# A change to a kernel

A Trainium2 kernel in raw Bass. Each change is traced through the code before it is run; then its result is given, and at the end why.

## The inputs

From the reference program:

~~~python
D_MODEL = 1024
BATCH = 1
SEQ = 2048
DEPTH = 1
DEC_BATCH = 8
DEC_SEQ = 4
PAST_LEN = 16384
PAGE_SIZE = 128
M_HEADS = 4
M_QK_DIM = 64
M_V_DIM = 128
M_WIDTH = M_HEADS * M_V_DIM
M_CHUNK = 128
FORGET_BIAS = 3.0
A_HEADS = 8
A_KV_HEADS = 2
A_GROUP = A_HEADS // A_KV_HEADS
A_HEAD_DIM = 64
A_WIDTH = A_HEADS * A_HEAD_DIM
WINDOW = 128
ROPE_THETA = 10000.0
D_FF = 2816
CONV_W = 3
EPS = 1e-6
SPLIT_SIZES = (M_HEADS * M_QK_DIM, M_HEADS * M_QK_DIM, M_WIDTH, M_WIDTH, M_HEADS, M_HEADS,
               A_WIDTH, A_KV_HEADS * A_HEAD_DIM, A_KV_HEADS * A_HEAD_DIM, 2 * D_MODEL)
D_IN_PROJ = sum(SPLIT_SIZES)
kernel_name = "hybrid_mlstm_swa_convffn_step"
F32 = jnp.float32
_drawn_inputs = setup_inputs
def setup_inputs(seed: int = 0) -> dict:
    key = jax.random.key(seed)
    ks = jax.random.split(key, 24)
    nrm = jax.random.normal
    D = D_MODEL
    return {
        "x_prompt": nrm(ks[0], (BATCH, SEQ, D), F32),
        "x_sample": nrm(ks[1], (DEC_BATCH, DEC_SEQ, D), F32),
        "state_mlstm_C": 0.5 * nrm(ks[2], (DEPTH, DEC_BATCH, M_HEADS, M_QK_DIM, M_V_DIM), F32),
        "state_mlstm_n": 0.5 * nrm(ks[3], (DEPTH, DEC_BATCH, M_HEADS, M_QK_DIM), F32),
        "state_mlstm_m": nrm(ks[4], (DEPTH, DEC_BATCH, M_HEADS), F32),
        "cache_swa_k": nrm(ks[5], (DEPTH, DEC_BATCH, WINDOW, A_KV_HEADS, A_HEAD_DIM), F32),
        "cache_swa_v": nrm(ks[6], (DEPTH, DEC_BATCH, WINDOW, A_KV_HEADS, A_HEAD_DIM), F32),
        "state_ffn_conv": nrm(ks[7], (DEPTH, DEC_BATCH, CONV_W - 1, 2 * D_FF), F32),
        "g_mix": 1.0 + 0.05 * nrm(ks[8], (DEPTH, D), F32),
        "w_in": nrm(ks[9], (DEPTH, D, D_IN_PROJ), F32) * D ** -0.5,
        "b_igate": 0.1 * nrm(ks[10], (DEPTH, M_HEADS), F32),
        "b_fgate": FORGET_BIAS + 0.5 * nrm(ks[11], (DEPTH, M_HEADS), F32),
        "g_mhead": 1.0 + 0.05 * nrm(ks[12], (DEPTH, M_HEADS, M_V_DIM), F32),
        "a_sinks": 0.5 * nrm(ks[13], (DEPTH, A_KV_HEADS, A_GROUP), F32),
        "w_a": nrm(ks[14], (DEPTH, M_WIDTH, D), F32) * M_WIDTH ** -0.5,
        "w_b": nrm(ks[15], (DEPTH, A_WIDTH, D), F32) * A_WIDTH ** -0.5,
        "w_out": nrm(ks[16], (DEPTH, D, D), F32) * D ** -0.5,
        "g_ffn": 1.0 + 0.05 * nrm(ks[17], (DEPTH, D), F32),
        "w_up": nrm(ks[18], (DEPTH, D, 2 * D_FF), F32) * D ** -0.5,
        "w_conv": nrm(ks[19], (DEPTH, CONV_W, 2 * D_FF), F32) * CONV_W ** -0.5,
        "b_conv": 0.02 * nrm(ks[20], (DEPTH, 2 * D_FF), F32),
        "w_down": nrm(ks[21], (DEPTH, D_FF, D), F32) * D_FF ** -0.5,
        "g_final": 1.0 + 0.05 * nrm(ks[22], (D,), F32),
    }
def setup_inputs(seed=0):
    import zlib
    import numpy as np
    out = dict(_drawn_inputs(seed))
    spreads = {}
    factors = {'g_mhead': 3.567, 'a_sinks': 122.508, 'b_conv': 3.761}
    for name, (base, spread) in spreads.items():
        noise = np.random.default_rng([zlib.crc32(name.encode()), seed]).standard_normal(out[name].shape)
        drawn = base * np.exp(spread * noise) if base else spread * noise
        out[name] = __import__('jax').numpy.asarray(drawn.astype(out[name].dtype))
    for name, factor in factors.items():
        out[name] = (out[name] * factor).astype(out[name].dtype)
    return out
~~~

## The kernel

This version passes the check below. Parts that the changes do not touch are left out, as marked.

~~~python
import math
from contextlib import ExitStack
import concourse.bass as bass
from concourse import mybir
F32 = mybir.dt.float32
F32R = mybir.dt.float32r
ALU = mybir.AluOpType
ACT = mybir.ActivationFunctionType
AX = mybir.AxisListType
P = 128
D = 1024
KT = D // P
# ... lines 13 to 22 left out
FT = FF // P
# ... lines 24 to 67 left out
def project_phase(nc, a, scratch, ctx, ev, sb, pb, next_ev):
    def wait(engine, name, count):
        if not (isinstance(count, int) and count <= 0):
            engine.wait_ge(ev(name), count)
# ... lines 72 to 74 left out
    low, high = scratch["low"], scratch["high"]
# ... lines 76 to 79 left out
    raw = [k8(low[:, 2112 * i:2112 * i + 2112]) for i in range(WRAWS)]
# ... lines 81 to 92 left out
    xs, blank = sb("a_xs", [P, KT, SAMP]), low[:, 6400:6625]
    sout = [low[:, 6400:6528], low[:, 6528:6656], high[:, 9232:9360], sb("a_sout", [P, 66])[:]]
    samp_ps = pb("a_samp", [P, 512])
    G = GROUP_A
    slot = lambda n: n if n < G else (n - 1) % G
# ... lines 98 to 112 left out
    def _(sp):
# ... lines 114 to 118 left out
        def weights(j):
# ... lines 120 to 122 left out
            wait(sp, "w_lo", j - WRAWS + 1)
# ... lines 124 to 131 left out
        def rows_out(n):
            wait(sp, "pp_read", last_of(n))
            done = next_ev("last_rows") if n == N - 1 else ev(f"row_out{slot(n)}")
            sp.dma_start(prs[CHUNK_AT[n]], out[slot(n)][:]).then_inc(done, 16)
        def weights_again(j):
            _, c0, w = PIECES[j]
            sp.wait_ge(ev("w_lo"), NP)
# ... lines 139 to 146 left out
        def ahead():
# ... lines 148 to 150 left out
            sp.dma_start(low[:, 0:KT * TB].rearrange("p (k t) -> p k t", k=KT), xns[:, :, 0:TB]).then_inc(next_ev("gx_in"), 16)
            for u in range(GRAWS):
                at = KT * TB + KT * P * u
                sp.dma_start(k8(low[:, at:at + KT * P]), a["w_mix"][:, :, C_MO + P * u:C_MO + P * u + P]
# ... lines 155 to 189 left out
        for q in range(G):
            sp.wait_ge(ev(f"row_out{q}"), 16 * len([n for n in range(N - 1) if n != SAMPLE and slot(n) == q]))
        sp.wait_ge(ev("samp_out"), 16 * (8 + 4 * len(ROWS)))
    @block.tensor
    def _(pe):
# ... lines 195 to 225 left out
        for i, (n, c0, w, pieces) in enumerate(order):
            wait(pe, "pp_read", i - 3)
            for x, t, ready in ((xh, wh, (("w_hi", pieces), ("x_hi", n + 1))), (xl, wh, (("x_lo", n + 1),)), (xh, wl, (("w_lo", pieces),))):
                for name, count in ready:
                    wait(pe, name, count)
                for k in range(KT):
                    mm = pe.matmul(pp[i % 4][:, 0:w], x[slot(n)][:, k, :], t[:, k, c0:c0 + w],
                                   start=(k == 0 and t is wh and x is xh), stop=(k == KT - 1 and t is wl))
            mm.then_inc(ev("proj"), 1)
            norm_sum(sum_at.get(i, N))
            norm_rows(rows_at.get(i, N))
# ... lines 237 to 239 left out
    def _(act):
# ... lines 241 to 246 left out
        def x_high(n):
# ... lines 248 to 254 left out
            act.activation(xh[slot(n)][:], xn[n % 2][:], ACT.Copy).then_inc(ev("x_hi"), 1)
# ... lines 256 to 269 left out
        for i, (n, c0, w, pieces) in enumerate(order):
# ... lines 271 to 279 left out
            if c0 == 0:
                wait(act, f"row_out{slot(n)}", 16 * use(n))
            act.activation(out[slot(n)][:, c0:c0 + w], pp[i % 4][:, 0:w], ACT.Copy).then_inc(ev("pp_read"), 1)
# ... lines 283 to 288 left out
    def _(dve):
        def reduce(n):
# ... lines 291 to 294 left out
            dve.tensor_reduce(ssum[:], xsq[:].rearrange("p k t -> p t k"), AX.X, ALU.add).then_inc(ev("ssum_ready"), 1)
        def variance(n):
# ... lines 297 to 300 left out
            dve.tensor_scalar(rvar[:], pst[:, 0:1], 1.0 / D, EPS, ALU.mult, ALU.add).then_inc(ev("rvar_ready"), 1)
# ... lines 302 to 310 left out
        def x_low(n):
# ... lines 312 to 318 left out
            dve.tensor_tensor(xl[slot(n)][:], xn[n % 2][:], xh[slot(n)][:].bitcast(F32), ALU.subtract).then_inc(ev("x_lo"), 1)
        def w_low(j):
# ... lines 321 to 324 left out
            dve.tensor_tensor(wl[:, :, c0:c0 + w], raw[j % WRAWS][:, :, 0:w], wh[:, :, c0:c0 + w].bitcast(F32), ALU.subtract
                              ).then_inc(ev("w_lo"), 1)
# ... lines 327 to 373 left out
SPANS = 5
TB = (SEQ + SAMP) // SPANS
MO = 4
SGN = MO + 2 * KT
GUNITS = SPANS * SGN
# ... lines 379 to 394 left out
def mixer_phase(nc, a, scratch, ctx, ev, sb, pb, next_ev):
    def wait(engine, name, count):
        if not (isinstance(count, int) and count <= 0):
            engine.wait_ge(ev(name), count)
# ... lines 399 to 402 left out
    low, high = scratch["low"], scratch["high"]
# ... lines 404 to 467 left out
    raw = [low[:, KT * TB + KT * P * i:KT * TB + KT * P * i + KT * P] for i in range(GRAWS)]
    wh = [sb(f"gwh{i}", [P, KT * P], F32R) for i in range(GWS)]
    wl = [sb(f"gwl{i}", [P, KT * P], F32R) for i in range(GWS)]
    xs = low[:, 0:KT * TB]
# ... lines 472 to 502 left out
    def _(sp):
# ... lines 504 to 547 left out
        def units(n, k):
            for u, h in PLACES[n][k]:
# ... lines 550 to 553 left out
                if u % SGN == 4 and u // SGN + 1 < SPANS:
# ... lines 555 to 643 left out
    def unit_act(act, u):
        wait(act, "gmm", 2 * (u + 1))
        wait(act, f"sg_out{u % 2}", 16 * (u // 2))
        if u >= GUNITS - 2:
            wait(act, "gx_lo", KT * SPANS)
# ... lines 649 to 717 left out
    def gates_dve(dve):
        dve.wait_ge(ev("gz_in"), 48)
        dve.tensor_tensor(gz[:], gz[:], bc(small_b[:, None, :], [P, N, 8]), ALU.add).then_inc(ev("gz_ready"), 1)
# ... lines 721 to 754 left out
    def pool_qk(pool, n, q):
# ... lines 756 to 760 left out
        pool.tensor_tensor(ak[q][:].rearrange("p a b -> p (a b)"), rc[:, 512:640], rs[:, 512:640], ALU.add
                           ).then_inc(ev("ak_ready"), 1)
        for g in range(KVH):
            half_of = lambda t: t[:, 256 * g:256 * g + 256].rearrange("p (j d) -> p j d", j=AG)
            ins = pool.tensor_tensor(aq[q][:, :, g, :], half_of(rc), half_of(rs), ALU.add)
# ... lines 766 to 820 left out
    def run_dve_states(dve):
        dve.wait_ge(ev("lastv_ready"), 1)
        for c in range(CHUNKS):
# ... lines 824 to 826 left out
            dve.tensor_tensor(m0all[:, c + 1, :], mlall[:, c, :], lastv[:, 1, c, :], ALU.add).then_inc(ev("m0_step"), 1)
# ... lines 828 to 960 left out
    def mix_dve_max(dve, n, q, mask="mask_s"):
        wait(dve, "a_done", n)
        wait(dve, "dx_ready", n - 1)
        dve.tensor_tensor(am[:], p3[:].rearrange("p (h s) -> p h s", h=MH), bc(K(mask)[:, None, :], [P, MH, P]), ALU.add
# ... lines 965 to 977 left out
    def mix_dve_mask(dve, n, q):
        dve.wait_ge(ev(f"mr_in{q}"), 16 * ((n - S + 1) // 2))
        dve.tensor_tensor(decays[q][:], decays[q][:], bc(K("mask_t")[:, None, :], [P, MH, P]), ALU.add
# ... lines 981 to 991 left out
    def mix_dve_last(dve, n, q):
# ... lines 993 to 1000 left out
        dve.tensor_tensor(m0[:], m0[:], P_LAST[:, 0:4], ALU.add).then_inc(ev("m_ready"), 1)
    def mix_dve_sm(dve, n, q, i):
# ... lines 1003 to 1005 left out
        dve.scalar_tensor_tensor(sm[i][:], p45[:].rearrange("p a (b c) -> p (a b) c", b=2), SCALE,
                                 bc(band[:, None, :], [P, AG, 256]), ALU.mult, ALU.add).then_inc(ev("sm_ready"), 1)
# ... lines 1008 to 1015 left out
    def mix_dve_pn(dve, n, q, i):
        wait(dve, "p_ready", 2 * n - 1 + i)
        dve.tensor_tensor(sden[i][:], ske[i][:], sum_[i][:], ALU.add).then_inc(ev("sden_ready"), 1)
# ... lines 1019 to 1034 left out
    def mix_dve_h(dve, n, q):
        wait(dve, "intra_done", n)
        wait(dve, "hn_ready", n - 1)
        for e in range(2):
            ins = dve.tensor_tensor(nu[:, e::2, :], inr[:, e::2, :], p67[:, e, 0:2 * DA].rearrange("p (h s) -> p h s", h=2),
                                    ALU.add)
# ... lines 1041 to 1051 left out
    def mix_dve_h2(dve, n, q):
        wait(dve, "hq_ready", n)
        dve.tensor_reduce(hv[:], hq[:], AX.X, ALU.add).then_inc(ev("hv1_ready"), 1)
        wait(dve, "hv1_ready", n)
        dve.tensor_scalar(hv[:], hv[:], 1.0 / DV, EPS, ALU.mult, ALU.add).then_inc(ev("hv2_ready"), 1)
# ... lines 1057 to 1060 left out
    def mix_dve_c(dve, n, q):
        wait(dve, "cup", n - 1)
        wait(dve, "c_ready", n - 1)
        for j in range(2):
            ins = dve.scalar_tensor_tensor(cst8[:, j, :], cst8[:, j, :], decall[:, row_of(n), j:j + 1], p67[:, 0, DA * j:DA * j + DA],
                                           ALU.mult, ALU.add)
# ... lines 1067 to 1179 left out
    def samp_dve_sm(dve):
# ... lines 1181 to 1183 left out
        dve.scalar_tensor_tensor(t, p45[:, :, 0:P + SAMP], SCALE, bc(K("samp")[:, None, :], [P, KVH, P + SAMP]), ALU.mult, ALU.add
# ... lines 1185 to 1200 left out
    def samp_dve_pn(dve):
        t = sm[0][:].rearrange("p a b -> p (a b)")[:, 0:2 * (P + SAMP)].rearrange("p (g c) -> p g c", g=KVH)
        wait(dve, "p_ready", 2 * S - 1)
        dve.tensor_tensor(sden[0][:, 0:KVH], ske[0][:, 0:KVH], sum_[0][:, 0:KVH], ALU.add).then_inc(ev("sden_ready"), 2)
# ... lines 1205 to 1286 left out
    def samp_dve_c(dve, half):
        dve.wait_ge(ev("decs_ready"), 1)
        for b in range(4 * half, 4 * half + 4):
            dve.wait_ge(ev("cup_s"), b + 1)
            for j in range(2):
                ins = dve.scalar_tensor_tensor(cs[:, j, b, :], cs[:, j, b, :], decs[:, SEQS * j + b:SEQS * j + b + 1],
                                               bank_of(b)[:, DA * j:DA * j + DA], ALU.mult, ALU.add)
# ... lines 1294 to 1364 left out
    def _(dve):
# ... lines 1366 to 1390 left out
        dve.tensor_reduce(sinkr[:], sinkj[:], AX.X, ALU.add).then_inc(ev("sinkr_ready"), 1)
# ... lines 1392 to 1533 left out
SPANS = 5
TB = (SEQ + SAMP) // SPANS
MO = 4
SGN = MO + 2 * KT
RAWS = 3
PAIRS = 3
# ... lines 1540 to 1545 left out
QUAD = 512
# ... lines 1547 to 1552 left out
PRODUCTS = (("a11", "b11", 0), ("s2", "t2", 1), ("s3", "t3", 2), ("s1", "t1", 3), ("a12", "b21", 0), ("a22", "t4", 2), ("s4", "b22", 3))
NQ = len(PRODUCTS)
# ... lines 1555 to 1568 left out
def plan():
    units = []
    for b in range(SPANS):
# ... lines 1572 to 1582 left out
AT = {u: v for v, u in enumerate(PLAN)}
C_UNITS = SPANS * 2 * KT
DONE, FIRST, CHUNK = [], [0], []
# ... lines 1586 to 1589 left out
QC = [[FIRST[AT["q", n, j]] for j in range(NQ)] for n in range(FT * PAIRS)]
# ... lines 1591 to 1593 left out
def banks():
    bank, before, count, at = [], [], [0] * 8, 0
    for v, (kind, b, i) in enumerate(PLAN):
# ... lines 1597 to 1601 left out
        elif kind == "down":
# ... lines 1603 to 1605 left out
        before.append([count[m] for m in mine])
# ... lines 1607 to 1612 left out
def split_until(v):
    return min(FIRST[v + 1] + AHEAD_W - (1 if v < C_UNITS else 0), len(CHUNK))
# ... lines 1615 to 1618 left out
def posts():
    out = {}
    for n in range(FT * PAIRS):
        v = behind(n)
        steps = (("c12", "taps1"), ("taps0",), ("product",), ("high",), ("low",))
        if PLAN[v][0] == "down":
            steps = (("c12", "taps1"), ("taps0",), ("product", "high"), ("low",))
# ... lines 1626 to 1635 left out
def ffn_phase(nc, a, scratch, ctx, ev, sb, pb, next_ev):
    def wait(engine, name, count):
        if not (isinstance(count, int) and count <= 0):
            engine.wait_ge(ev(name), count)
    hhs, sgs, xrs, xns, sums = scratch["mixed"], scratch["gates"], scratch["x_res"], scratch["x_norm"], scratch["sums"]
    raw, sgm, heads, gates0, ghd = ahead_of_ffn(scratch)
    low, high = scratch["low"], scratch["high"]
# ... lines 1643 to 1650 left out
    with ExitStack() as early:
# ... lines 1652 to 1654 left out
        xspan = [k8(low[:, 0:KT * TB]), es("f_xspan", [P, KT, TB])]
# ... lines 1656 to 1666 left out
    xres = low[:, 0:KT * W2].rearrange("p (k t) -> p k t", k=KT)
    at = KT * W2
    ones, taps = low[:, at:at + P], low[:, at + P:at + P + 8 * FT].rearrange("p (f c) -> p f c", f=FT)
# ... lines 1670 to 1672 left out
    slot = {"s4": quad(3 * QUAD), "a11": quad(6 * QUAD), "a12": quad(7 * QUAD), "s3": quad(8 * QUAD)}
# ... lines 1674 to 1681 left out
    a22 = [quad(at), quad(4 * QUAD)]
    slot["s1"], slot["s2"] = quad(AHEAD_G), quad(AHEAD_G + QUAD)
    assert at + QUAD <= AHEAD_G and AHEAD_G + 2 * QUAD <= HIGH
    fsq, facc = [nrm[:, WIDE * i:WIDE * i + WIDE] for i in range(2)], nrm[:, 2 * WIDE:4 * WIDE]
    def role(n, name):
        return a22[n % 2] if name == "a22" else slot[name]
    def role_event(n, name):
        if name == "a22":
            return f"in_a22_{n % 2}", 16 * (n // 2 + 1)
        return f"in_{name}", 16 * (n + 1 - (FT if name in ("s1", "s2", "s4") else 0))
# ... lines 1692 to 1716 left out
    def chunk_ready(engine, e):
# ... lines 1718 to 1721 left out
        elif kind == "down":
            d = DOWN_N[v]
            engine.wait_ge(ev(f"d_in{d % 3}"), sum(16 * pieces_of(i) for i in range(d % 3, d + 1, 3)))
        else:
            name = PRODUCTS[i][0]
            if n < FT and name[0] == "s":
                engine.wait_ge(ev("sum_ready"), 4 * n + int(name[1]))
            else:
                engine.wait_ge(ev(role_event(n, name)[0]), role_event(n, name)[1])
# ... lines 1731 to 1744 left out
    def chunk_source(e):
# ... lines 1746 to 1752 left out
        return role(n, PRODUCTS[i][0]), QUAD
    ring_slot = lambda t, e, w=QUAD: t[:, QUAD * (e % RING):QUAD * (e % RING) + w]
    prep_at = {AT["out", SPANS - 1, 1]: (0, 0), AT["out", SPANS - 1, 2]: (0, 1), AT["out", SPANS - 1, 4]: (0, 2), AT["out", SPANS - 1, 5]: (0, 3)}
# ... lines 1756 to 1760 left out
    sums_at = {}
    for _n in range(FT):
        for _j, _which in ((1, (1, 2)), (2, (3,)), (6, (4,))):
            e = QC[_n][_j]
            v = next(v for v in range(len(PLAN)) if split_until(v) > e) - 1
            sums_at.setdefault(v, []).extend((_n, w) for w in _which)
    norm_at = {}
    for _b in range(SPANS):
        _v = AT["branch", _b + 1, 0] if _b + 1 < SPANS else AT["q", 0, 2]
# ... lines 1770 to 1785 left out
    for e in range(len(CHUNK)):
# ... lines 1787 to 1796 left out
        elif n >= FT:
            issue.setdefault(at_unit, []).append(("role", n, PRODUCTS[i][0]))
        else:
            for name in {0: ("a22", "a11"), 2: ("s3",), 4: ("a12",)}.get(i, ()):
                issue.setdefault(at_unit, []).append(("role", n, name))
    store_at = {}
    for v, items in sums_at.items():
        store_at.setdefault(v + 1, []).extend(items)
    @block.sync
    def _(sp):
        def load_unit(v):
            kind, b, i = PLAN[v]
            wait(sp, "w_lo", FIRST[v - RAWS + 1])
# ... lines 1810 to 1815 left out
        def load_down(d):
            wait(sp, "w_lo", FIRST[DOWN_AT[d - 3]] + 1 if d >= 3 else 2 * C_UNITS)
            for x, src in down_pieces(d):
                sp.dma_start(down_raw[d % 3][:, x:x + src.shape[-1]], src).then_inc(ev(f"d_in{d % 3}"), 16)
        def load_role(n, name):
            r = tile_of(n)
            old = n - (2 if name == "a22" else 1)
            j = [x[0] for x in PRODUCTS].index(name)
            if old >= 0:
                wait(sp, "w_lo", QC[old][j] + 1)
            elif name in ("a11", "a12", "s3"):
                wait(sp, "h_lo", KT * SPANS)
            elif n == 1:
                wait(sp, "w_lo", 2 * C_UNITS)
            else:
                wait(sp, "h_lo", KT)
            if n - 1 < FT and n > 0:
                if name == "a11":
                    wait(sp, "sum_ready", 4 * (n - 1) + 3)
                if name == "a12":
                    wait(sp, "sum_ready", 4 * (n - 1) + 4)
            if name[0] == "s":
                wait(sp, f"{name}_out", 16 * min(n, FT))
            halves_of = {"a11": (0, 0), "a12": (0, QUAD), "s3": (1, 0), "a22": (1, QUAD)}
# ... lines 1840 to 1844 left out
            sp.dma_start(role(n, name), src).then_inc(ev(role_event(n, name)[0]), 16)
        def store_sum(n, w):
            sp.wait_ge(ev("sum_ready"), 4 * n + w)
            sp.dma_start(sums[tile_of(n), w - 1], slot[f"s{w}"]).then_inc(ev(f"s{w}_out"), 16)
# ... lines 1849 to 1856 left out
        def gates_in(b, o):
            wait(sp, "mixed_lo", KT * (b - 1) + o + 1)
# ... lines 1859 to 1872 left out
        def stage_in(p, k):
# ... lines 1874 to 1877 left out
            elif k == 0:
# ... lines 1879 to 1882 left out
            elif k == 1 and p > 1:
# ... lines 1884 to 1893 left out
        def xres_in(p):
            if p == 0:
                sp.wait_ge(ev("xn_out"), 32 * SPANS)
            else:
                sp.wait_ge(ev("y_out"), stored(p))
            sp.wait_ge(ev("x1_out"), 32 * SPANS)
# ... lines 1900 to 1904 left out
        for v, (kind, b, i) in enumerate(PLAN):
            for item in issue.get(v, ()):
                if item[0] == "unit":
                    load_unit(item[1])
                elif item[0] == "down":
# ... lines 1910 to 1912 left out
            for n, w in store_at.get(v, ()):
# ... lines 1914 to 1932 left out
            if kind == "out":
                if i == 4:
                    span_out(b, 0)
                if b + 1 < SPANS:
# ... lines 1937 to 1940 left out
            if v == AT["q", 0, 0]:
                span_out(SPANS - 1, 1)
            if v in (AT["q", 1, 2], AT["q", 2, 0]):
                normed_out(SPANS - 1, 0 if v == AT["q", 1, 2] else 1)
# ... lines 1945 to 1964 left out
        for w in range(1, 5):
            sp.wait_ge(ev(f"s{w}_out"), 16 * FT)
    @block.tensor
    def _(pe):
        def product(out, e0, K, xhi, xlo, start=True, stop=True, low=None, at=0):
            cut = lambda t, k: ring_slot(t, e0 + k // 4)[:, P * (k % 4):P * (k % 4) + P]
            for k in range(K):
                if k % 4 == 0:
                    wait(pe, "w_hi", e0 + k // 4 + 1)
                if low:
                    wait(pe, low, at + k + 1)
                for x in (xhi, xlo):
                    pe.matmul(out, cut(wh, k), x(k), start=(start and k == 0 and x is xhi), stop=False, skip_group_check=not start or not stop)
            for k in range(K):
                if k % 4 == 0:
                    wait(pe, "w_lo", e0 + k // 4 + 1)
# ... lines 1981 to 1986 left out
        def final_sum(p):
            w = WIDTH[p]
            wait(pe, "facc_ready", 2 * KT * (p + 1))
            wait(pe, "rt_ready", SPANS)
# ... lines 1991 to 1993 left out
        for v, (kind, b, i) in enumerate(PLAN):
            if kind in ("branch", "down"):
                if kind == "branch" and i == 0 and b > 0:
                    wait(pe, "h_lo", KT * (b + 1))
                for s in range(2):
                    n = BANK[v][s]
                    wait(pe, f"ps_read{n}", BEFORE[v][s])
                    if kind == "branch":
                        product(ps[n][:, 0:TB], FIRST[v] + s, MO, lambda k: hh[:, MO * s + k, :], lambda k: hl[:, MO * s + k, :],
                                low="h_lo" if v == 0 else None, at=MO * s)
# ... lines 2004 to 2010 left out
            elif kind == "out":
                n = BANK[v][0]
                wait(pe, f"ps_read{n}", BEFORE[v][0])
                product(ps[n][:, 0:TB], FIRST[v], KT, lambda k: mh[:, k, :], lambda k: ml[:, k, :],
                        low="mixed_lo" if i == 0 else None, at=KT * b)
            else:
# ... lines 2017 to 2024 left out
                elif i == 1:
                    wait(pe, "v_ready", n)
                elif i == 2:
                    wait(pe, "c21_ready", n)
                elif i == 3:
                    wait(pe, "c12_ready", n)
                elif i == 4:
                    wait(pe, "a_ready", n + 1)
                elif i == 5:
# ... lines 2034 to 2047 left out
    def _(act):
# ... lines 2049 to 2081 left out
        def prep_high(p, k):
# ... lines 2083 to 2085 left out
            if p == 0 and k == 0:
                act.wait_ge(ev("mm_done"), DONE[AT["branch", SPANS - 1, KT - 1]])
                act.wait_ge(ev("mixed_lo"), KT * SPANS)
                act.wait_ge(ev("xn_out"), 32 * (SPANS - 1))
            elif k == 0:
# ... lines 2091 to 2132 left out
            evacuated(act, AT["down", p, KT * (len(PARTS) - 1) + k], s)
            if p < END and x == 0:
                act.wait_ge(ev("x_lo"), 12 * (p + 2))
            wait(act, "facc_ready", 2 * KT * p + x - 1)
            act.activation(fsq[x % 2][:, 0:w], xres[:, k, w * s:w * s + w], ACT.Square).then_inc(ev("fsq_ready"), 1)
        def final_root(p):
            w = WIDTH[p]
            for s in range(2):
                act.wait_ge(ev("fst_done"), 2 * p + s + 1)
                act.activation(facc[:, WIDE * s:WIDE * s + w], stp[:, 0:w], ACT.Sqrt, bias=eps[:], scale=1.0 / D).then_inc(ev("frt_ready"), 1)
        def weighted(k):
            act.wait_ge(ev("fsq_ready"), 2 * KT * END + 2 * k + 2)
            t = xres[:, k, 0:2 * WIDTH[END]]
            act.activation(t, t, ACT.Identity, scale=gfin[:, k:k + 1]).then_inc(ev("y_weighted"), 1)
        h_high(0, 0)
        w_high(0)
        w_high(1)
        for k in range(1, KT):
            h_high(0, k)
        for e in range(2, FIRST[2]):
            w_high(e)
        gates(0, 0)
        split = FIRST[2]
        for v, (kind, b, i) in enumerate(PLAN):
            for e in range(split, split_until(v)):
                w_high(e)
            split = max(split, split_until(v))
            if kind == "q" and i == 1:
                first_copy(b)
            if kind == "q" and i == 5:
                c11(b)
            for name, n in post.get(v, ()):
                if name == "taps0":
                    scaled(n, 0)
                if name == "product":
                    gelu(n)
                if name == "high":
                    g_high(n)
            if kind == "q" and i == 6:
                scaled(b, 1)
            if v + 1 < len(PLAN) and PLAN[v + 1][0] == "branch":
                gates(*PLAN[v + 1][1:])
            if v and PLAN[v - 1][0] == "branch":
                mixed_high(*PLAN[v - 1][1:])
            if kind == "out":
                square(b, i)
                if b + 1 < SPANS:
                    if i == 2:
                        outgates(b + 1)
                    if 3 <= i < 7:
                        for k in (2 * i - 6, 2 * i - 5):
                            h_high(b + 1, (k + MO) % KT)
            if kind == "branch" and b > 0 and i == 1:
                if b == 1:
                    act.wait_ge(ev("f_par"), 16 * (3 + BLOCKS))
                    act.wait_ge(ev("fones_ready"), 1)
                root(b - 1)
            if v == AT["q", 0, 3]:
                root(SPANS - 1)
            if v in prep_at:
                prep_high(*prep_at[v])
            for p, x in fin_sq.get(v, ()):
                final_square(p, x)
            if v in fin_root:
                final_root(fin_root[v])
            if kind == "down" and b == END and i // KT + 1 == len(PARTS):
                for x in (2 * (i % KT), 2 * (i % KT) + 1):
                    final_square(END, x)
                if i % KT:
                    weighted(i % KT - 1)
        weighted(KT - 1)
        final_root(END)
        for k in range(0, KT, MO):
            act.wait_ge(ev("y_ready"), KT * END + k + MO)
            for h, lo, hi, x in pair_halves(END)[1:]:
                act.dma_start(a["o_y"][h, k:k + MO].rearrange("k p t -> p k t")[:, :, lo:hi], xres[:, k:k + MO, x:x + hi - lo]
                              ).then_inc(ev("ys_out"), 16)
    @block.vector
    def _(dve):
        def w_low(e):
# ... lines 2213 to 2238 stand in the diff
            dve.scalar_tensor_tensor(sgm[:, k, :], hl[:, k, :].bitcast(F32), ghd[:, k:k + 1], sgm[:, k, :], ALU.mult, ALU.mult
                                     ).then_inc(ev("h_gated"), 1)
        head_of = lambda b, k: heads[:, k, :] if b == 0 else hl[:, k, :].bitcast(F32)
        def h_low(b, k):
            wait(dve, "h_hi", KT * b + (k + 1 if b == 0 else k + 5 if k < MO else k - 3))
            src = sgm[:, k, :] if k < MO else head_of(b, k)
            dve.tensor_tensor(hl[:, k, :], src, hh[:, k, :].bitcast(F32), ALU.subtract).then_inc(ev("h_lo"), 1)
        def mixed_low(b, o):
            wait(dve, "mixed_hi", KT * b + o + 1)
            dve.tensor_tensor(ml[:, o, :], gate_tile(o, 0), mh[:, o, :].bitcast(F32), ALU.subtract).then_inc(ev("mixed_lo"), 1)
        def invert(b):
            dve.wait_ge(ev("rt_ready"), b + 1)
            dve.wait_ge(ev("f_par"), 16 * (3 + BLOCKS))
            dve.reciprocal(rinv, rinv).then_inc(ev("rinv_ready"), 1)
            dve.wait_ge(ev("rinv_ready"), b + 1)
        def x_normed(b, k):
            wait(dve, "x1_out", 32 * b + 16 * (k // MO + 1))
            t = xspan[b % 2][:, k, :]
            dve.scalar_tensor_tensor(t, t, gffn[:, k:k + 1], rinv, ALU.mult, ALU.mult).then_inc(ev("rinv_used"), 1)
        def prep_sums(p, k):
            n, w = 4 * p + k, WIDTH[p]
            st = stage[n % 2].rearrange("p (h t) -> p h t", h=2)
            b11, b12, b21, b22 = (st[:, h, w * s:w * s + w] for h in range(2) for s in range(2))
            t1, t2, t3, t4 = (tsum[:, j, 0:w] for j in range(4))
            dve.wait_ge(ev(f"stage_in{n % 2}"), 16 * (n // 2 + 1))
            if k == 0 and p > 0:
                dve.wait_ge(ev("g_lo"), FT * p)
            wait(dve, "x_lo", 3 * n)
            dve.tensor_tensor(t1, b11, b12, ALU.subtract).then_inc(ev("t1_ready"), 1)
            dve.tensor_tensor(t3, b12, b22, ALU.subtract)
            dve.wait_ge(ev("t1_ready"), n + 1)
            dve.tensor_tensor(t2, b22, t1, ALU.add).then_inc(ev("t2_ready"), 1)
            dve.wait_ge(ev("t2_ready"), n + 1)
            dve.tensor_tensor(t4, b21, t2, ALU.subtract).then_inc(ev("t_ready"), 1)
        def prep_lows(p, k):
            n, w = 4 * p + k, WIDTH[p]
            st = stage[n % 2].rearrange("p (h t) -> p h t", h=2)
            dve.wait_ge(ev("x_hi"), 3 * n + 1)
            dve.tensor_tensor(xtl[:, 0, k, 0:w], st[:, 0, 0:w], xth[:, 0, k, 0:w].bitcast(F32), ALU.subtract).then_inc(ev("x_lo"), 1)
            dve.wait_ge(ev("x_hi"), 3 * n + 2)
            dve.tensor_tensor(xtl[:, 1:3, k, 0:w], st[:, 1, 0:2 * w].rearrange("p (j t) -> p j t", j=2), xth[:, 1:3, k, 0:w].bitcast(F32),
                              ALU.subtract).then_inc(ev("x_lo"), 1)
            dve.wait_ge(ev("x_hi"), 3 * n + 3)
            dve.tensor_tensor(xtl[:, 3:7, k, 0:w], tsum[:, :, 0:w], xth[:, 3:7, k, 0:w].bitcast(F32), ALU.subtract).then_inc(ev("x_lo"), 1)
        def difference(n):
            w = WIDTH[pair_of(n)]
            dve.wait_ge(ev("mm_done"), group_done(n, 1))
            dve.wait_ge(ev("a_ready"), n + 1)
            dve.tensor_tensor(value[:, 0:w], ps[1][:, 0:w], u[1][:, 2 + w:2 + 2 * w], ALU.subtract).then_inc(ev("v_ready"), 1)
        def third(n):
            dve.wait_ge(ev("mm_done"), group_done(n, 2))
            dve.wait_ge(ev("v_ready"), n + 1)
            for t, f in pieces(pair_of(n), u[1], 1):
                ins = dve.tensor_tensor(t, f(ps[2]), f(value), ALU.add)
            ins.then_inc(ev("u3_ready"), 1)
        def c22(n):
            dve.wait_ge(ev("mm_done"), group_done(n, 3))
            dve.wait_ge(ev("u3_ready"), n + 1)
            for t, f in pieces(pair_of(n), u[1], 1):
                ins = dve.tensor_tensor(t, t, f(ps[3]), ALU.subtract)
            ins.then_inc(ev("c22_ready"), 1)
        def c21(n):
            dve.wait_ge(ev("mm_done"), group_done(n, 5))
            dve.wait_ge(ev("v_ready"), n + 1)
            for t, f in pieces(pair_of(n), u[1], 0):
                ins = dve.tensor_tensor(t, f(ps[2]), f(value), ALU.add)
            ins.then_inc(ev("c21_ready"), 1)
        def c12(n):
            dve.wait_ge(ev("mm_done"), group_done(n, 6))
            for t, f in pieces(pair_of(n), u[0], 1):
                ins = dve.tensor_tensor(t, f(ps[3]), f(value), ALU.subtract)
            ins.then_inc(ev("c12_ready"), 1)
        def taps_of(n, s):
            p, f = pair_of(n), tile_of(n)
            tap = lambda j: taps[:, f, 4 * s + j:4 * s + j + 1]
            dve.wait_ge(ev(f"scaled{s}"), n + 1)
            dve.wait_ge(ev(f"head{s}"), n + 1)
            for o, t in shifted(p, c[s], u[s], 1):
                ins = dve.scalar_tensor_tensor(o, t, tap(1), o, ALU.mult, ALU.add)
            ins.then_inc(ev(f"tap{s}"), 1)
            dve.wait_ge(ev(f"tap{s}"), n + 1)
            for o, t in shifted(p, c[s], u[s], 0):
                ins = dve.scalar_tensor_tensor(o, t, tap(0), o, ALU.mult, ALU.add)
            ins.then_inc(ev(f"conv{s}"), 1)
        def product(n):
            w2 = 2 * WIDTH[pair_of(n)]
            dve.wait_ge(ev("gelu_ready"), n + 1)
            dve.wait_ge(ev("conv1"), n + 1)
            dve.tensor_tensor(c[0][:, 0:w2], c[0][:, 0:w2], c[1][:, 0:w2], ALU.mult).then_inc(ev("hid_ready"), 1)
        def g_low(n):
            w2 = 2 * WIDTH[pair_of(n)]
            dve.wait_ge(ev("g_hi"), n + 1)
            hi, lo = gh[n % SLOTS_G]
            dve.tensor_tensor(lo[:, 0:w2], c[0][:, 0:w2], hi[:, 0:w2].bitcast(F32), ALU.subtract).then_inc(ev("g_lo"), 1)
        def final_invert(p):
            w = WIDTH[p]
            dve.wait_ge(ev("frt_ready"), 2 * p + 2)
            t = facc.rearrange("p (s t) -> p s t", s=2)[:, :, 0:w]
            dve.reciprocal(t, t).then_inc(ev("finv_ready"), 1)
            dve.wait_ge(ev("finv_ready"), p + 1)
        def y_normed(p, k):
            w = WIDTH[p]
            two = lambda t: t.rearrange("p (s t) -> p s t", s=2)
            t = two(xres[:, k, 0:2 * w])
            dve.scalar_tensor_tensor(t, t, gfin[:, k:k + 1], two(facc)[:, :, 0:w], ALU.mult, ALU.mult).then_inc(ev("y_ready"), 1)
        h_low(0, 0)
        w_low(0)
        w_low(1)
        for k in range(1, KT):
            h_low(0, k)
        dve.memset(ones, 1.0)
        dve.memset(eps[:], EPS)
        dve.memset(oc[:], 0.0).then_inc(ev("fones_ready"), 1)
        for e in range(2, FIRST[2]):
            w_low(e)
        split = FIRST[2]
        residuals = 0
        for v, (kind, b, i) in enumerate(PLAN):
            if kind == "q":
                if i == 2:
                    difference(b)
                elif i == 3:
                    third(b)
                elif i == 4:
                    c22(b)
                elif i == 6:
                    c21(b)
            names = post.get(v, ())
# ... lines 2367 to 2374 stand in the diff
            for name, n in names:
                if name == "taps1":
                    taps_of(n, 1)
                elif name == "taps0":
                    taps_of(n, 0)
                elif name == "product":
                    product(n)
                elif name == "low":
                    g_low(n)
            if kind == "branch":
                wait(dve, "sg_ready", KT * b + i + 1)
                dve.wait_ge(ev("mm_done"), DONE[v] - 1)
                dve.tensor_tensor(gate_tile(i, 0), gate_tile(i, 0), ps[BANK[v][0]][:, 0:TB], ALU.mult).then_inc(ev(f"ps_read{BANK[v][0]}"), 1)
                if i:
                    mixed_low(b, i - 1)
                dve.wait_ge(ev("mm_done"), DONE[v])
                dve.tensor_tensor(gate_tile(i, 1), gate_tile(i, 1), ps[BANK[v][1]][:, 0:TB], ALU.mult).then_inc(ev(f"ps_read{BANK[v][1]}"), 1)
                if b > 0 and 2 <= i < 6:
                    if i == 2:
                        invert(b - 1)
                    for k in (2 * i - 4, 2 * i - 3):
                        x_normed(b - 1, k)
            elif kind == "out":
                if i == 0:
                    mixed_low(b, KT - 1)
                    residuals += len(span_halves(b))
                    dve.wait_ge(ev("xr_in"), 16 * residuals)
                dve.wait_ge(ev("mm_done"), DONE[v])
                t = xspan[b % 2][:, i, :]
                dve.tensor_tensor(t, ps[BANK[v][0]][:, 0:TB], t, ALU.add).then_inc(ev(f"ps_read{BANK[v][0]}"), 1)
                if b + 1 < SPANS and 3 <= i < 7:
                    for k in (2 * i - 6, 2 * i - 5):
                        if k < MO:
                            h_gate(b + 1, k)
                        h_low(b + 1, (k + MO) % KT)
            elif kind == "down":
                part, o = i // KT, i % KT
                w = WIDTH[b]
                if part == 0 and o == 0:
                    dve.wait_ge(ev("xres_in"), 32 * (b + 1))
                for s in range(2):
                    dve.wait_ge(ev("mm_done"), DONE[v] - 1 + s)
                    t = xres[:, o, w * s:w * s + w]
                    dve.tensor_tensor(t, ps[BANK[v][s]][:, 0:w], t, ALU.add).then_inc(ev(f"ps_read{BANK[v][s]}"), 1)
            if v in span4_at:
                if v == min(span4_at):
                    invert(SPANS - 1)
                for k in span4_at[v]:
                    x_normed(SPANS - 1, k)
            if v in prep_low:
                prep_lows(*prep_low[v])
            if v in prep_at:
                prep_sums(*prep_at[v])
            if v in fin_invert:
                final_invert(fin_invert[v])
            if v in fin_y:
                y_normed(*fin_y[v])
        final_invert(END)
        w = WIDTH[END]
        two = lambda t: t.rearrange("p (s t) -> p s t", s=2)
        for k in range(KT):
            dve.wait_ge(ev("y_weighted"), k + 1)
            t = two(xres[:, k, 0:2 * w])
            dve.tensor_tensor(t, t, two(facc)[:, :, 0:w], ALU.mult).then_inc(ev("y_ready"), 1)
    @block.gpsimd
    def _(pool):
        def copy(dst, src):
            unit = ones[:, 0:1] if len(src.shape) == 2 else (ones[:, 0:1, None] if len(src.shape) == 3 else ones[:, 0:1, None, None])
            return pool.tensor_tensor(dst, src, unit.to_broadcast(list(src.shape)), ALU.mult)
        def mix(b, o):
            for i in range(2):
                evacuated(pool, AT["branch", b, o], i)
            pool.tensor_tensor(gate_tile(o, 0), gate_tile(o, 0), gate_tile(o, 1), ALU.add).then_inc(ev("mixed"), 1)
        def total(b, o):
            wait(pool, "sq_ready", KT * b + o + 1)
            if o:
                wait(pool, "acc_ready", KT * b + o)
                pool.tensor_tensor(acc, acc, sq[o % 2], ALU.add).then_inc(ev("acc_ready"), 1)
            else:
                wait(pool, "st_done", b)
                copy(acc, sq[0]).then_inc(ev("acc_ready"), 1)
        def head(n, s):
            p, f = pair_of(n), tile_of(n)
            wait(pool, f"conv{s}", n)
            if n % FT == 0:
                wait(pool, "x_lo", 12 * (p + 1))
            if s and p == END:
                pool.wait_ge(ev("v_ready"), n + 1)
            ins = copy(u[s][:, 0:2], oc[:, 1, f, 2 * s:2 * s + 2])
            if p == END:
                ins = copy(by_half(u[s], 0), cst[:, :, f, 8 * s:8 * s + 8].rearrange("p h (s j) -> p h s j", s=BS))
            ins.then_inc(ev(f"head{s}"), 1)
        def tail(n, s):
            p, f = pair_of(n), tile_of(n)
            pool.wait_ge(ev("c22_ready" if s else "c12_ready"), n + 1)
            pool.wait_ge(ev(f"head{s}"), n + 1)
            w = WEND if p == END else 2 * WIDTH[p]
            ins = copy(oc[:, 1, f, 2 * s:2 * s + 2], u[s][:, w:w + 2])
            if p == END:
                ins = copy(oc[:, :, f, 4 + 8 * s:12 + 8 * s].rearrange("p h (s j) -> p h s j", s=BS), by_half(u[s], STEPS))
            ins.then_inc(ev("tail_ready"), 1)
        def final_total(p, x):
            k, s = x // 2, x % 2
            w = WIDTH[p]
            wait(pool, "fsq_ready", 2 * KT * p + x + 1)
            t = facc[:, WIDE * s:WIDE * s + w]
            if k:
                wait(pool, "facc_ready", 2 * KT * p + x - 1)
                pool.tensor_tensor(t, t, fsq[x % 2][:, 0:w], ALU.add).then_inc(ev("facc_ready"), 1)
# ... lines 2484 to 2489 stand in the diff
                mix(b, i)
            elif kind == "out":
                total(b, i)
            if v == AT["q", 0, 0]:
                for s in (1, 0):
                    head(0, s)
            for name, n in post.get(v, ()):
# ... lines 2497 to 2505 stand in the diff
                for x in (2 * (i % KT), 2 * (i % KT) + 1):
                    final_total(END, x)
def build(nc, a):
    scratch = {
        "normed": nc.dram_tensor("xn_rows", [P, KT, (CHUNKS + 1) * P], F32).ap(),
        "rows": nc.dram_tensor("proj_rows", [CHUNKS + 1, P, WROW], F32).ap(),
        "mixed": nc.dram_tensor("mixer_rows", [P, KT, SEQ + SAMP], F32).ap(),
        "maxima": nc.dram_tensor("chunk_maxima", [CHUNKS, MH * P], F32).ap(),
        "gates": nc.dram_tensor("gate_rows", [SPANS, SGN, P, TB], F32).ap(),
        "x_res": nc.dram_tensor("x_rows", [P, KT, SEQ + SAMP], F32).ap(),
        "x_norm": nc.dram_tensor("xn_ffn_rows", [P, KT, SEQ + SAMP], F32).ap(),
        "sums": nc.dram_tensor("up_sums", [FT, 4, P, QUAD], F32).ap(),
    }
    def events_of(tag):
        events = {}
        def ev(name):
            if name not in events:
                events[name] = nc.alloc_semaphore(tag + name)
            return events[name]
        return ev, events
    (ev_a, all_a), (ev_m, all_m), (ev_f, _) = (events_of(t) for t in ("a_", "m_", "f_"))
    def phase(program, ev, next_ev):
        with ExitStack() as ctx:
            program(nc, a, scratch, ctx, ev, lambda n, s, d=F32: ctx.enter_context(nc.sbuf_tensor(n, s, d)),
                    lambda n, s: ctx.enter_context(nc.psum_tensor(n, s, F32)), next_ev)
    with ExitStack() as outer:
        for name, width in (("low", 2 * KT * TB), ("high", HIGH), ("ghd", MO)):
            scratch[name] = outer.enter_context(nc.sbuf_tensor("both_" + name, [P, width], F32))
        phase(project_phase, ev_a, ev_m)
        nc.clear_and_free_semaphores(list(all_a.values()))
        nc.all_engine_barrier()
        phase(mixer_phase, ev_m, ev_f)
        nc.clear_and_free_semaphores(list(all_m.values()))
        nc.all_engine_barrier()
        phase(ffn_phase, ev_f, None)
def kernel(**inputs):
    import numpy as np
    import concourse.bacc as _bacc
    from concourse.bass_utils import run_bass_kernel_spmd as _run
    g = {k: np.asarray(v) for k, v in inputs.items()}
    f = np.float32
    x = np.zeros((CHUNKS + 3, P, KT, P), f)
    x[:CHUNKS] = g["x_prompt"][0].reshape(CHUNKS, P, KT, P).transpose(0, 3, 2, 1)
    xs = g["x_sample"].reshape(SAMP, D)
    x[CHUNKS, :, :, :SAMP] = xs.reshape(SAMP, KT, P).transpose(2, 1, 0)
    xb = np.concatenate([g["x_prompt"][0].reshape(BLOCKS, PT, D), xs.reshape(BLOCKS, BS * STEPS, D)], 1)
    xb = xb.transpose(0, 2, 1).reshape(BLOCKS, KT, P, T)
    w = g["w_in"][0].reshape(KT, P, -1).transpose(1, 0, 2)
    wmix = np.concatenate([w[..., 0:1536], w[..., 1544:2312], w[..., 1536:1544]], -1)
    def tiled(w, k):
        w = w.reshape(k, P, -1, P).transpose(2, 1, 0, 3)
        return w.reshape(w.shape[0], P, k * P)
    gate = tiled(g["w_in"][0][:, 2312:], KT).reshape(2, KT, P, KT * P).transpose(1, 0, 2, 3)
    br = np.stack([tiled(g["w_a"][0], 4), tiled(g["w_b"][0], 4)], 1)
    up = tiled(g["w_up"][0], KT).reshape(2, FT, P, KT * P).transpose(1, 0, 2, 3)
    dn = g["w_down"][0]
    w_dn = np.stack([tiled(dn[i * GT * P:(i + 1) * GT * P], GT) for i in range(GROUPS)])
    w_dl = tiled(dn[GROUPS * GT * P:], LAST)
    taps = np.concatenate([g["w_conv"][0], g["b_conv"]], 0).reshape(4, 2, FT, P).transpose(2, 3, 1, 0).reshape(FT, P, 8)
    state = g["state_ffn_conv"][0].reshape(BLOCKS, BS, 2, 2, FT, P).transpose(0, 4, 5, 3, 1, 2).reshape(BLOCKS, FT, P, 16)
    pos = np.zeros((CHUNKS + 2, P), np.int32)
    pos[:CHUNKS] = np.arange(SEQ).reshape(CHUNKS, P)
    pos[CHUNKS, :SAMP] = 16384 + np.arange(SAMP) % STEPS
    inv = np.power(f(10000.0), -(np.arange(0, HD, 2).astype(f) / f(HD)), dtype=f)
    ang = (pos.astype(f)[..., None] * inv).astype(f).astype(np.float64)
    cos, sin = np.cos(ang).astype(f), np.sin(ang).astype(f)
    rope = np.stack([np.concatenate([cos, cos], -1), np.concatenate([-sin, sin], -1)], 2)
    ins = {
        "x": x, "xb": xb, "consts": _C, "rope": rope, "w_mix": wmix, "w_gate": gate, "w_br": br,
        "w_out": tiled(g["w_out"][0], KT), "w_up": up, "w_dn": w_dn, "w_dl": w_dl, "taps": taps, "conv_state": state,
        "g_mix": g["g_mix"][0].reshape(KT, P).T, "g_ffn": g["g_ffn"][0].reshape(KT, P).T,
        "g_final": g["g_final"].reshape(KT, P).T,
        "b_igate": g["b_igate"][0], "b_fgate": g["b_fgate"][0], "a_sinks": g["a_sinks"].reshape(-1),
        "g_mhead": g["g_mhead"].reshape(-1),
        "cache_k": g["cache_swa_k"][0].reshape(SEQS, WIN, P).transpose(1, 0, 2),
        "cache_v": g["cache_swa_v"][0].reshape(SEQS, WIN, P).transpose(1, 0, 2),
        "state_cn": np.concatenate([g["state_mlstm_C"][0], g["state_mlstm_n"][0][..., None]], -1).transpose(1, 2, 0, 3),
        "state_m": np.repeat(g["state_mlstm_m"][0], STEPS, 0),
    }
    outs = {"o_pk": (P, P), "o_pv": (P, P), "o_pcn": (MH, DK, DA), "o_pm": (1, MH),
# ... lines 2586 to 2608 left out
~~~

## The check

Each version is built for the chip and then run in the instruction-level simulator with its race detector on. The run must end, and the outputs must be finite and agree with the reference within bounds. A version can fail by a data race, a semaphore race, a deadlock, NaN or inf, wrong values, a read of memory that it has not written, or a refusal by the build. The simulator fills memory that was never written with NaN and refuses most reads of bytes that still belong to an earlier tile.

## Change 1, to the kernel above

~~~diff
--- before.py
+++ after.py
@@ -2213,26 +2213,6 @@
             src, w = chunk_source(e)
             wait(dve, "w_hi", e + 1)
             dve.tensor_tensor(ring_slot(wl, e, w), src, ring_slot(wh, e, w).bitcast(F32), ALU.subtract).then_inc(ev("w_lo"), 1)
-        def weight_sum(n, w):
-            if w == 1:
-                wait(dve, *role_event(n, "s3"))
-                wait(dve, *role_event(n, "a22"))
-                x, y = slot["s3"], role(n, "a22")
-                if n == 0:
-                    dve.wait_ge(ev("mixed_lo"), KT * SPANS)
-            elif w == 2:
-                wait(dve, *role_event(n, "a11"))
-                dve.wait_ge(ev("sum_ready"), 4 * n + 1)
-                x, y = slot["s1"], slot["a11"]
-            elif w == 3:
-                x, y = slot["s3"], slot["a11"]
-            else:
-                wait(dve, *role_event(n, "a12"))
-                dve.wait_ge(ev("sum_ready"), 4 * n + 2)
-                x, y = slot["s2"], slot["a12"]
-            if w != 3:
-                wait(dve, f"s{w}_out", 16 * n)
-            dve.tensor_tensor(slot[f"s{w}"], x, y, ALU.add).then_inc(ev("sum_ready"), 1)
         def h_gate(b, k):
             wait(dve, "hh_in0", 16 * (b + 1))
             wait(dve, "sgm_ready", b + 1)
@@ -2367,8 +2347,6 @@
             for name, n in names:
                 if name == "c12":
                     c12(n)
-            for n, w in sums_at.get(v, ()):
-                weight_sum(n, w)
             for e in range(split, split_until(v)):
                 w_low(e)
             split = max(split, split_until(v))
@@ -2484,6 +2462,32 @@
             else:
                 wait(pool, "y_ready", KT * p)
                 copy(t, fsq[x % 2][:, 0:w]).then_inc(ev("facc_ready"), 1)
+        def weight_sum(n, w):
+            if w == 1:
+                wait(pool, *role_event(n, "s3"))
+                wait(pool, *role_event(n, "a22"))
+                x, y = slot["s3"], role(n, "a22")
+                if n == 0:
+                    pool.wait_ge(ev("mixed_lo"), KT * SPANS)
+            elif w == 2:
+                wait(pool, *role_event(n, "a11"))
+                pool.wait_ge(ev("sum_ready"), 4 * n + 1)
+                x, y = slot["s1"], slot["a11"]
+            elif w == 3:
+                x, y = slot["s3"], slot["a11"]
+            else:
+                wait(pool, *role_event(n, "a12"))
+                pool.wait_ge(ev("sum_ready"), 4 * n + 2)
+                x, y = slot["s2"], slot["a12"]
+            if n:
+                pool.wait_ge(ev("w_lo"), QC[n - 1][(3, 1, 2, 6)[w - 1]] + 1)
+            elif w == 4:
+                pool.wait_ge(ev("w_lo"), 2 * C_UNITS)
+            if w == 3:
+                pool.wait_ge(ev("sum_ready"), 4 * n + 2)
+            else:
+                wait(pool, f"s{w}_out", 16 * n)
+            pool.tensor_tensor(slot[f"s{w}"], x, y, ALU.add).then_inc(ev("sum_ready"), 1)
         pool.wait_ge(ev("fones_ready"), 1)
         for v, (kind, b, i) in enumerate(PLAN):
             if kind == "branch":
@@ -2497,9 +2501,12 @@
                 if name == "c12":
                     for s in (1, 0):
                         tail(n, s)
+                if name == "low":
                     if n + 1 < FT * PAIRS:
                         for s in (0, 1):
                             head(n + 1, s)
+            for n, w in sums_at.get(v, ()):
+                weight_sum(n, w)
             for p, x in fin_sq.get(v, ()):
                 final_total(p, x)
             if kind == "down" and b == END and i // KT + 1 == len(PARTS):
~~~

### Trace

**1. Hunks.**
- Hunk 1 deletes `weight_sum` from the vector block. It touched slots s1..s4, `a11`, `a12`, `a22`, `sum_ready`, `s{w}_out` and the role events.
- Hunk 2 deletes its call on the vector queue, which stood after `c12(n)` and before `w_low(e)`.
- Hunk 3 defines `weight_sum` on gpsimd. It adds waits on `w_lo`, and for w=3 a wait on `sum_ready`.
- Hunk 4 moves `head(n + 1, s)` from post step "c12" to post step "low", and calls the sums on gpsimd after the posts of unit v.

**2. Operand legality.** `pool.tensor_tensor(slot[f"s{w}"], x, y, ALU.add)` takes fp32 tiles of QUAD=512 columns that DMA also fills or stores, so all are in SBUF. The Trainium skill's PSUM page bars GpSimd from PSUM only. `slot`, `role`, `role_event` and `sums_at` belong to the enclosing function and `QC` to the module, so the names resolve in the new block.

**3. Does a sum overwrite a slot still being split?** The vector queue used to put `w_low` reads of tile n-1 before the sum of n. Now `pool.wait_ge(ev("w_lo"), QC[n - 1][(3, 1, 2, 6)[w - 1]] + 1)` has to do it. PRODUCTS puts s2 at 1, s3 at 2, s1 at 3 and s4 at 6, so w=1..4 map to 3, 1, 2, 6, which is correct. `w_low(e)` first runs `wait(dve, "w_hi", e + 1)`, so the count also covers the scalar engine's read. For n=1, w=1 the wait is QC[0][3]+1; for n=21, w=4 it is QC[20][6]+1. Both name the slot's last split.

**4. First trip, n=0.**
- w=1 writes s1 at `AHEAD_G`. The wait `mixed_lo` >= 8*5=40 is carried over.
- w=2 waits `sum_ready` >= 1, which follows that same wait.
- w=3 rewrites s3, whose load `wait(pool, *role_event(n, "s3"))` was awaited by w=1.
- w=4 writes `quad(3 * QUAD)`. The definition of `quad` is left out, but `load_role` guards the neighbouring `quad(4 * QUAD)` with `w_lo` >= 2*C_UNITS. C_UNITS=5*16=80 gives 160, and the new `elif w == 4` waits for exactly that. If this is the old raw ring, all of its two chunks per unit have been split by then. The omitted layout keeps this from being fully proved.

**5. Gpsimd against itself.** The skill's GPSIMD page says consecutive Pool instructions are no barrier between cores; each dependence needs a wait or an explicit drain.
- w=2 reads s1 after `sum_ready` >= 4n+1.
- w=4 reads s2 after 4n+2.
- w=3 overwrites s3, read by w=1, after the new wait for 4n+2.
- w=1 of n+1 rewrites s1, read by w=2 of n. It waits for s3's load, which waited for `s3_out`, whose store waited for `sum_ready` 4n+3.
- w=2 of n+1 rewrites s2, read by w=4 of n. It waits for 4(n+1)+1=4n+5, beyond w=4's count of 4n+4.

All are ordered.

**6. Could `sum_ready` count the wrong sum?** w=3 and w=4 may both be in flight, because w=4 waits only for 4n+2. A consumer at 4n+3 would err if w=4 finished first. Both increments come from one engine; each core takes instructions in order, and an instruction completes when all eight are done, so w=4 cannot complete before w=3. `final_total` likewise keeps two `facc_ready` increments in flight by waiting for `x - 1`. No different producer can meet the wait.

**7. Consumers and reloads that lost the vector order.**
- ACT's `chunk_ready` waits `sum_ready` 4n+j; `w_low` follows through `w_hi`.
- `store_sum` waits 4n+w.
- Reload of `a11` waits 4(n-1)+3, covering readers w=2 and w=3. Reload of `a12` waits 4(n-1)+4.
- Reload of `a22` for n+2 waits QC[n][5]+1. The s1 chunk at index 3 precedes it on ACT and needed 4n+1, so w=1 has read.
- At n=FT=22, s1 is reloaded after QC[21][3]+1; chunk index 1 before it needed 4*21+2, so w=2 has read.
- At n=22, s2 is reloaded after QC[21][1]+1 and `s2_out`. Neither covers w=4 of tile 21, which reads s2.

**8. That last s2 reload.** Did the old version close it by vector order? The old w=4 was issued in the unit before the split of chunk 6, later than chunk 1's `w_low`, so `w_lo` QC[21][1]+1 did not cover it there either. SP's earlier `store_sum(21, 4)`, which waits 88, would close it if placed ahead of the load; the placement lines for `at_unit` are left out. An SP wait on a `w_lo` between w=4's issue and chunk 6 could have helped only the old version. No printed wait ahead of that load shows one. This stays a residual risk, not a finding.

**9. Deadlock through sums.** `sums_at` uses the unit before the split. At unit v, gpsimd runs mix/total, posts, then sums; ACT needs them at v+1. On the out units, `total(4, i)` needs ACT's `square` at v, which precedes v+1. In q units, `tail(n)` needs `c12_ready` from the vector queue at the same v, and `c12` precedes `w_low` there. The added `w_lo` counts belong to tile n-1, split well before. `s{w}_out` stores stand at v+1 of earlier tiles. No cycle appears.

**10. Moved heads.** At "c12", `head(n+1)` waits `conv0` >= n+1, which comes only from taps0 one step later; there it would stall the sums behind it. At "low", both conv counts were issued in earlier units. The steps of n span five units (four on down), and tile n+1 follows seven q units later, so `head(n+1)` should precede `tail(n+1)` and `taps_of(n+1)`; `behind` is left out. For END, s=1 waits `v_ready` n+2, satisfied at q(n+1,2), near the new place where the q units of tile n+1 follow directly. The values are unchanged: the source `oc` row f was written by `tail` FT tiles earlier or, in the first pair, by the vector queue's `dve.memset(oc[:], 0.0)`, and n+1 has another f. At n=21, `head(22)` waits `x_lo` 24, after the sums of tile 21 by program position, so no sum is trapped behind it.

**11. Weighing.** No certain fault was found. The riskiest new access is gpsimd's write of s4 (and of s1..s3) over bytes that the vector engine split; `QC[n - 1][(3, 1, 2, 6)[w - 1]] + 1` and the 2*C_UNITS wait close it. What remains is a race at the s2 reload of tile 22, or a stall through unseen placement. The forecast is a pass.

Verdict before the run: it passes the check (chance of passing: 83 in 100).

### Result

The version passed the check. It also gave the right result on a Trainium2 chip.

## Why change 1 passed

A near version deadlocked:

~~~text
DeadlockException: Deadlock detected!
simulate(): machine quiescent with 8 timeline(s) still parked — deadlock:
  Core 0: PL waits for DVE, DVE waits for ACT, ACT waits for PL.
  Core 0: PL is stuck at I-37442 (TensorTensor, kernel.py:2421): f_conv0 (Sem136) is 0 and must be >= 1. DVE I-33192 (TensorScalarPtr, kernel.py:2301) would add 1, but comes 3 instructions after I-33187, where DVE is stuck; 65 more instructions would add to it.
  Core 0: DVE is stuck at I-33187 (TensorTensor, kernel.py:2215): f_w_hi (Sem146) is 173 and must be >= 174. ACT I-28833 (Activation, kernel.py:2054) would add 1, but comes 1 instruction after I-28832, where ACT is stuck; 592 more instructions would add to it.
[cut]
~~~

From that version to this one:

~~~diff
--- before.py
+++ after.py
@@ -2502,4 +2502,5 @@
                     for s in (1, 0):
                         tail(n, s)
+                if name == "low":
                     if n + 1 < FT * PAIRS:
                         for s in (0, 1):
~~~

It could most easily have broken in gpsimd queue order, because the sums now stand behind whatever gpsimd waits for first.

`head(n + 1, s)` runs `wait(pool, f"conv{s}", n)` with its own n one higher. For s=0 that increment comes from "taps0", one step after "c12". The vector loop issues `w_low(e)` before "taps0" of the same unit. `w_low` waits for `w_hi`, and the scalar engine's split of a summed chunk waits for `sum_ready` in `chunk_ready`.

With the heads still under "c12", the near version closed this cycle. PL was stuck with f_conv0 at 0, needing 1, which is `head(1, 0)`. DVE was stuck at f_w_hi 173, needing 174, 3 instructions before the conv increment. ACT was 1 instruction short of that `w_hi` and waited for PL. Its own wait is cut from the message; it is likely `sum_ready`.

The one differing line, `if name == "low":`, puts the heads where both conv counts have been issued in earlier units, so the sums behind them can run.

In the kernel before the change the sums ran on the vector queue, so heads under "c12" held no sum back. The Trainium skill's PSUM page calls the scalar, vector and GpSimd queues strict FIFO, so one of these engines that waits runs nothing later in its queue. The message confirms the cycle.

The trace in hindsight. Step 10 decided it: at "c12" the head "would stall the sums behind it". It named the stall without following it through `w_hi` to the closed cycle.

Step 9 is false in "The added `w_lo` counts belong to tile n-1": at n=0, w=4 the count is `2 * C_UNITS`, 160, from the branch and out chunks, as step 4 had said.

Step 4 rested on the left-out `quad`, step 8 on the left-out placement of loads, and step 10 on the left-out `behind`. The pass settles these doubts for the simulator: no race was reported at the s2 reload of tile 22, and no stall. The chip run gave the right result, which does not by itself prove that every order there is guarded.

To carry over. When work moves to another engine's queue, check each wait already standing ahead of it there: if that wait's increment depends, through other engines, on the moved work, the queues deadlock.
